# A change to a kernel

A Trainium2 kernel in raw Bass. Each change is traced through the code before it is run; then its result is given, and at the end why.

## The inputs

From the reference program:

~~~python
D_MODEL = 1024
BATCH = 1
SEQ = 256
DEPTH = 2
N_A_LAYERS = (DEPTH + 1) // 2
N_B_LAYERS = DEPTH - N_A_LAYERS
HEAD_DIM = 64
MEM_HEADS = 4
MEM_WIDTH = MEM_HEADS * HEAD_DIM
PRIMARY_WIDTH = D_MODEL - MEM_WIDTH
B_HEADS = PRIMARY_WIDTH // HEAD_DIM
CONV_CH = PRIMARY_WIDTH
CONV_WIDTH = 31
D_FF = 256 * ((8 * D_MODEL // 3 + 255) // 256)
MOBA_BLOCK = 256
MOBA_TOPK = 3
Q_CHUNK = 16
ROPE_THETA = 500000.0
ROPE_DIM = HEAD_DIM // 4
EPS = 1e-6
DEPTH_2 = 1
N_HEADS_A = 4
HEAD_DIM_A = 64
W_A = N_HEADS_A * 2 * HEAD_DIM_A
N_HEADS_B = 4
HEAD_DIM_B = D_MODEL // 8
W_B = N_HEADS_B * HEAD_DIM_B
CONV_W = 4
Q_BLOCK = 128
MLSTM_CHUNK = 64
N_IN = 4 * W_A + 5 * W_B + 2 * N_HEADS_B + 2 * D_MODEL
_drawn_inputs = setup_inputs
def setup_inputs(seed=0):
    out = dict(first_inputs(seed))
    for name, value in second_inputs(seed + 1).items():
        if name != "x":
            out[name + "_2"] = value
    return out
def setup_inputs(seed=0):
    import zlib
    import numpy as np
    out = dict(_drawn_inputs(seed))
    spreads = {}
    factors = {'ffn1_norm_g': 7.608,
     'mix_norm_g': 7.482,
     'mem_norm_g': 8.0,
     'mem_q_norm_g': 8.0,
     'mem_k_norm_g': 8.0,
     'ffn2_norm_g': 8.0,
     'a_ln_g': 48.816,
     'a_ln_b': 41.936,
     'kv_norm_g': 35.354,
     'k_norm_g': 35.449,
     'b_q_norm_g': 40.296,
     'norm_a_2': 197.76,
     'a_dw_bias': 8.0,
     'norm_pre_2': 8.0,
     'norm_post_2': 64.0,
     'b_if_2': 8.0,
     'conv_qk_2': 56.433,
     'lambda_qk_2': 8.0,
     'norm_b_2': 64.0,
     'w_a_2': 2.699,
     'w_b_2': 6.522}
    for name, (base, spread) in spreads.items():
        noise = np.random.default_rng([zlib.crc32(name.encode()), seed]).standard_normal(out[name].shape)
        drawn = base * np.exp(spread * noise) if base else spread * noise
        out[name] = __import__('jax').numpy.asarray(drawn.astype(out[name].dtype))
    for name, factor in factors.items():
        out[name] = (out[name] * factor).astype(out[name].dtype)
    return out
~~~

## The kernel

This version passes the check below. Parts that the changes do not touch are left out, as marked.

~~~python
from contextlib import ExitStack
import concourse.bass as bass
import numpy as np
from concourse import mybir
F32 = mybir.dt.float32
F32R = mybir.dt.float32r
BF16 = mybir.dt.bfloat16
I32 = mybir.dt.int32
ALU = mybir.AluOpType
ACT = mybir.ActivationFunctionType
AX = mybir.AxisListType.X
D = 1024
# ... lines 13 to 19 left out
SLOT = 1024
# ... lines 21 to 26 left out
SLOTS = 403
# ... lines 28 to 73 left out
    def __init__(self, sem, events, by=1):
        self.sem, self.by = sem, by
# ... lines 76 to 78 left out
    def now(self, event):
        assert self.events[self.n] == event, (self.events[self.n], event)
        self.n += 1
        return self.sem, self.by
    def at(self, event):
        return self.sem, self.value[event]
# ... lines 85 to 107 left out
    def ffn(which, l, mid=None):
# ... lines 109 to 159 left out
def buffers(nc, ctx):
    B = Space()
    def sb(name, shape, dt=F32, c=ctx):
        return c.enter_context(nc.sbuf_tensor(name, shape, dt))
    B.psum = ctx.enter_context(nc.psum_tensor("psum", [128, 8, 512], F32))
    B.bank = [B.psum[:, i, :] for i in range(8)]
    B.raw = sb("raw", [128, RAW, SLOT])
    B.whi = sb("whi", [128, SPLIT, SLOT + BESIDE], F32R)
    B.wlo = sb("wlo", [128, SPLIT, SLOT + BESIDE], F32R)
    B.acc = sb("acc", [128, 512])
    B.sqb = sb("sqb", [128, 2, 512])
    B.rowr = sb("rowr", [128, 2, S])
    B.identb = sb("identb", [128, 128], BF16)
# ... lines 173 to 176 left out
    B.maskb = sb("maskb", [128, 128], BF16)
    B.ident4 = sb("ident4", [128, 32])
    B.mhalf = sb("mhalf", [128, 16])
    x1, r1 = activations(1)
    B.x = [x0, x1]
    B.xh, B.xl = ([x[:, :, e, :] for x in (x0, x1)] for e in range(2))
    B.rh, B.rl = ([x[:, :, e, :] for x in (r0, r1)] for e in range(2))
    B.first = sb("first", [128, 80 + 8 * S])
    B.gcol = B.first[:, 0:80].rearrange("p (k g) -> p k g", k=8)
    B.hT = B.first[:, 80:80 + 8 * S].rearrange("p (k n) -> p k n", k=8)
    B.ident = sb("ident", [128, 128])
    B.ones = sb("ones", [128, 128])
    B.upper = sb("upper", [128, 128])
    B.alib = sb("alib", [128, 2, 4, S], BF16)
    B.hg = sb("hg", [128, 6, 64])
    B.small = sb("small", [128, 320])
    B.kTm = [sb(f"kTm{i}", [128, 2, S]) for i in range(2)]
    B.mkv2 = sb("mkv2", [128, 2, 2, 512])
    B.mkv = [B.mkv2[:, 0], B.mkv2[:, 1]]
    B.htmp = sb("htmp", [128, 2, 512])
    B.kblocks = [v.rearrange("p (a k t j) -> p a k t j", a=4, k=2, t=2) for v in (flat(B.kTm[1][:]), B.htmp[:, 0])]
# ... lines 198 to 209 left out
    B.mem = sb("memt", [128, 8, S], F32, mm)
    B.memr = B.mkv2[:].rearrange("p l t n -> p l (t n)")
    F0 = ffn_space(0)
    A = B.a = Space()
    mm.close()
    mx = ExitStack()
    A.taps = sb("taps", [128, 6, 35], F32, mx)
    A.tap4 = sb("tap4", [128, 4, 6, 8], F32, mx)
    A.w4 = sb("w4", [128, 5, 1024], F32, mx)
    A.hc = sb("hc", [128, 6, 32 + S], F32, mx)
    A.h4 = sb("h4", [128, 4, 4, 28 + S], F32, mx)
    A.cv = sb("cv", [128, 6, S], F32, mx)
    A.ln1 = sb("ln1", [128, 128], F32, mx)
    A.diag = sb("diag", [128, 2, 128], F32, mx)
    A.sg = sb("sgm", [128, 2, 512], F32, mx)
    A.gr = sb("grm", [128, 2, 512], F32, mx)
    A.qm = B.sqb[:, 0, :].rearrange("p (t n) -> p t n", t=2)
    A.sq = B.sqb[:, 1, :].rearrange("p (t n) -> p t n", t=2)
    A.qTm = B.acc[:].rearrange("p (k n) -> p k n", k=2)
    A.pbuf = [flat(B.htmp[:]), flat(A.sg[:])]
    A.ptbuf = [flat(A.gr[:]), flat(B.htmp[:])]
    mx.close()
    F1 = ffn_space(1)
    M = B.b = Space()
    kv = ExitStack()
    M.kT = sb("kT", [128, 6, S], F32, kv)
    M.vn = sb("vn", [128, 2, 768], F32, kv)
    M.cs = sb("cs", [128, 2, 2, 8], F32, kv)
    M.posi = sb("posi", [128, 2, 1], I32, kv)
    M.posf = sb("posf", [128, 2], F32, kv)
    M.freq = sb("freq", [128, 8], F32, kv)
    M.ang = sb("ang", [128, 2, 2, 8], F32, kv)
    M.rd = sb("rd", [128, 2, 2, 8], F32, kv)
    sb("even", [128, 20], F32, kv)
    F2 = ffn_space(2)
    mx = ExitStack()
    M.kn = sb("kn", [128, 2, 768], F32, mx)
    M.qn = sb("qn", [128, 2, D], F32, mx)
    M.rtmp = sb("rtmp1", [128, 2, 4, 96], F32, mx)
    M.qT = sb("qT", [128, 8, S], F32, mx)
    M.att = sb("att1", [128, 2, D], F32, mx)
    M.sq = M.att
    M.pbuf = [M.qn[:, 0, :], M.qn[:, 1, :], sb("pb1", [128, D], F32, mx), M.att[:, 0, :]]
    M.rwide = M.rtmp[:].rearrange("p t a b -> p (t a b)").rearrange("p (b n) -> p b n", n=S)
    M.kblocks = flat(M.qT[:])[:, 0:1536].rearrange("p (a k t j) -> p a k t j", a=4, k=6, t=2)
    M.obuf = M.att[:, 1, :].rearrange("p (b n) -> p b n", b=4)
    M.ptbuf = [flat(M.kn[:])[:, 0:D], sb("pt1", [128, D], F32, mx)]
    mx.close()
    kv.close()
    F3 = ffn_space(3)
    B.ffn = [F0, F1, F2, F3]
    T = B.t = Space()
    mx = ExitStack()
    T.va = sb("va", [128, 2, 512], F32, mx)
    T.vb = sb("vb", [128, 2, 512], F32, mx)
    T.zob = sb("zob", [128, 3, 2, 512], F32, mx)
    T.qk = sb("qk", [128, 8, 3 + S], F32, mx)
    T.qkc = sb("qkc", [128, 8, S], F32, mx)
    T.aq = sb("aq", [128, 8, S], F32, mx)
    T.ak = sb("ak", [128, 4, S], F32, mx)
    T.lam = sb("lam", [128, 8], F32, mx)
    T.gt = sb("gt", [128, 2, 8], F32, mx)
    T.gates = sb("gates", [128, 2, 64], F32, mx)
    T.bif = sb("bif", [128, 8], F32, mx)
    T.oa = sb("oa", [128, 2, 512], F32, mx)
    T.ob = sb("ob", [128, 2, 512], F32, mx)
    T.pbuf = sb("pb2", [128, 3, 512], F32, mx)
    T.ptbuf = sb("pt2", [128, 2, 256], F32, mx)
    T.wide = [flat(B.hT[:, 0:4, :]), flat(B.hT[:, 4:8, :]), flat(T.pbuf[:])[:, 0:1024]]
    T.wideT = [flat(T.ptbuf[:]), flat(T.pbuf[:])[:, 1024:1536]]
    T.ctap = T.ptbuf[:, 1, 0:32].rearrange("p (k t) -> p k t", t=4)
    T.lamr = T.ptbuf[:, 0, :].rearrange("p (a d) -> p a d", a=4)
    T.ga = flat(T.qk[:])[:, 0:2048].rearrange("p (a b) -> p a b", b=S)
    T.gb = T.aq
    T.nab = T.va
    T.gw = B.mkv2[:].rearrange("p l t n -> p (l t n)")[:, 0:256].rearrange("p (k n) -> p k n", k=8)
    T.blocks = [t.rearrange("p (q j) -> p q j", j=32)
                for t in (B.htmp[:, 0], B.htmp[:, 1], flat(B.kTm[0][:]), flat(B.kTm[1][:]))]
    T.xrow = [B.mkv2[:, t].rearrange("p t n -> p (t n)") for t in range(2)]
    mx.close()
    return B
def signals(nc, ctx):
    s = Space()
    def sig(name, events, by=1):
        return Signal(ctx.enter_context(nc.semaphore(name)), events, by)
    def steps(name):
        return Steps(ctx.enter_context(nc.semaphore(name)))
    T2 = range(2)
    P4 = range(4)
    ffn_pairs = [(f, p) for f in range(4) for p in range(PAIRS)]
    h_pairs = [(v, p) for v in range(7) for p in P4]
# ... lines 301 to 307 stand in the diff
    s.ld_pos, s.ld_ctap, s.ld_lam = sig("ld_pos", ["all"], 16), sig("ld_ctap", ["all"], 16), sig("ld_lam", ["all"], 16)
    s.ld_bif, s.ld_na, s.ld_nb = sig("ld_bif", ["all"], 16), sig("ld_na", ["all"], 16), sig("ld_nb", ["all"], 16)
    s.ld_gnp = sig("ld_gnp", ["all"], 16)
    s.ld_taps, s.ld_tap4 = sig("ld_taps", ["all"], 16), sig("ld_tap4", ["all"], 16)
    s.k_blocks = sig("mem_k_blocks_turned", T2)
    s.ld_kT = [sig(f"mem_kT{l}_moved", range(16), 16) for l in T2]
    s.kn_blocks = sig("moba_k_blocks_turned", T2)
    s.st_kn, s.ld_kn = sig("moba_k_out", range(8), 16), sig("moba_k_in", P4, 16)
    s.x_blocks = sig("x_blocks_turned", range(4))
    s.ld_rows = sig("x_rows_moved", range(16), 16)
    s.st_hc = sig("st_conv_in", range(3), 16)
    s.ld_h4 = sig("ld_conv_in", [(p, j) for p in range(3) for j in P4], 16)
    s.out_sp = sig("out_sp", range(2), 16)
    s.out_act = sig("out_act", range(2), 16)
    s.w4_first = sig("conv_weights_first", CONV_PE[:1])
    s.consts = sig("consts", ["ones", "ident", "upper", "identb", "mask", "half", "alib", "ident4"])
    s.fills = sig("fills", ["hc", "freq", "qk"])
    s.rstd = sig("rstd", [("n", 0), ("mem", 0), ("mem", 1), ("k0", 0), ("k0", 1), ("n", 1), ("qm", 0),
                          ("qm", 1), "ln", ("n", 2), ("k1", 0), ("k1", 1), ("n", 3), ("n", 4), ("kn", 0), ("kn", 1),
                          ("q", 0), ("q", 1), ("n", 5), ("n", 6), "ya", ("yb", 0), ("yb", 1),
                          ("out", 0)])
    s.pool_step = steps("pool_step")
    s.used = sig("slot_used", range(OUT2 + 4))
    s.pe_norm = sig("pe_norm", [(n, w) for n in range(7) for w in ("stat", "row") if w == "stat" or n in NORM_ROWS])
    s.pe_T = sig("pe_T", [(g, t, 0) for g in ("ya", "yb") for t in T2])
    s.pe_a = sig("pe_mix_a", ["qT", "mean", "var", "row"])
    s.pe_conv = sig("pe_conv", CONV_PE)
    s.pe_b = sig("pe_mix_b", [("qT", t, i) for t in T2 for i in T2])
    s.pe_c = sig("pe_mix_c", ["gt", "F"])
    s.zo0 = sig("zo_first_tile", range(3))
    s.att_s = sig("att_scores", jobs + jobs2)
    s.att_t = sig("att_turned", jobs + jobs2)
    s.att_v = sig("att_values", jobs + jobs2)
    s.tail = sig("out_sums", TAIL)
    s.hi = sig("w_hi", range(SLOTS))
    s.hi0 = sig("first_hi", range(2))
    gens = [("f0", c) for c in range(8)]
    gens += [(g, c) for g in ("mem0", "mem1") for c in range(8)]
    gens += [("m0", c) for c in range(8)]
    gens += [("o0", t, 0) for t in T2] + [("o0", c) for c in LN_ORDER]
    gens += [("f1", c) for c in range(8)]
    gens += [(g, 2 * p + j) for p in P4 for g in ("kv", "f2") for j in T2]
    gens += [("q", c) for c in range(8)]
    gens += [(g, c) for g in ("f3", "w2") for c in range(8)]
    gens += [(g, t, 0) for g in ("ya", "yb") for t in T2]
    gens += [("mg", c) for c in range(4)]
    s.x_hi = sig("x_hi", gens)
    s.x_lo = sig("x_lo", gens)
    s.recip_turned = sig("att_recip_turned", range(8))
    s.recip_wide = sig("att_recip_wide", range(8))
    s.o_hi, s.o_lo = sig("att_hi", range(8)), sig("att_lo", range(8))
    s.row = sig("norm_row", NORM_ROWS)
    s.sq = sig("squares", h_pairs)
    s.silu = sig("ffn_silu", ffn_pairs)
    s.g_hi = sig("ffn_hi", ffn_pairs)
    s.msq = sig("mem_squares", T2)
    s.a_sig = sig("conv_gate", range(3))
    s.cv_act = sig("conv_pe_out", CONV_PE)
    s.qm = sig("qm_rows", T2)
    s.kv = sig("mem_kv_rows", [(l, t) for l in T2 for t in T2])
    s.qT0 = sig("qT_mem", ["all"])
    s.mem_p = sig("mem_p", jobs[0:2])
    s.mem_pd = sig("mem_p_dve", ["half"])
    s.exp = sig("att_exp", jobs + jobs2)
    s.pt_act = sig("att_pT_act", jobs + jobs2)
    s.ln_sq = sig("ln_squares", range(6))
    s.hsq = sig("head_squares", [(k, t) for k in ("k0", "k1") for t in T2] + [("kn", t) for t in T2]
                + [(g, t) for t in T2 for g in ("q0", "q1")])
    s.sin = sig("rotary_sin", ["all"])
    s.rows_act = sig("rows_act", [("kn", 0), ("kn", 1), ("vn", 0), ("vn", 1)])
    s.qTb = sig("qT_moba", [(0, 0), (0, 1), (1, 0)])
    s.qTd = sig("qT_moba_dve", [(1, 1)])
    s.tap0 = sig("conv4_tap0", range(4))
    s.c_act = sig("mix_c_act", ["lam", "ln", ("qk", 0), ("qk", 1)])
    s.v_act = sig("v_rows_act", ["vb", "va"])
    s.ysq = sig("y_squares", [(k, j) for k in ("a", "b") for j in range(8)])
    s.zo_act = sig("zo_act", range(2))
    s.z_fn = sig("zo_fn", [1, 0, 2])
    s.expF = sig("mlstm_floor", P4)
    s.gab_act = sig("gab_sigmoid", range(4))
# ... lines 388 to 391 left out
    s.lo0 = sig("first_lo", ["half"])
# ... lines 393 to 419 left out
    s.rows_dve = sig("rows_dve", [(g, t) for t in T2 for g in ("q1", "q0")] + [("vn", 0), ("vn", 1)])
# ... lines 421 to 427 left out
    s.y = sig("y_rows", [(k, t) for k in ("ya", "yb") for t in T2])
# ... lines 429 to 431 left out
    s.fin = sig("out_rows", [(t, j) for t in T2 for j in T2])
    s.dve_step = steps("dve_step")
    return s
def conv_weights(B, c):
    A = B.a
    return (A.w4[:, CONV_PE.index(c), :].rearrange("p (g m n) -> p g m n", g=4, m=8), wide(A.tap4[:, :, c, :], 3, 32),
            wide(wide(B.ident4[:], 1, 8), 1, 4))
def tensor_engine(nc, B, s):
# ... lines 440 to 450 left out
        for n, (at, b) in enumerate(NORM):
# ... lines 452 to 484 left out
    def first_slots(x, banks):
        for slot in range(4):
            side(slot)
            h, l = weights(slot, 4, 256)
            for i in range(4):
# ... lines 490 to 498 left out
                if slot == 0 and i % 2:
                    pe.wait_ge(*(s.lo.at(0) if i == 3 else s.lo0.at("half")))
# ... lines 501 to 768 left out
    def mem_turn(i):
        pe.wait_ge(*s.mem_p.at(("a", i)))
        if i:
            pe.wait_ge(*s.mem_pd.at("half"))
# ... lines 773 to 1107 left out
def scalar_engine(nc, B, A, s):
# ... lines 1109 to 1113 left out
    def split_to(upto):
        while splits[0] <= min(upto, SLOTS - 1):
            i = splits[0]
            n = plan[i][2], plan[i][4]
            act.wait_ge(*s.w[i % RAW].at(i))
            if i >= SPLIT:
                act.wait_ge(*s.used.at(i - SPLIT))
            act.copy(held(hi_slot(B, i), *n), held(B.raw[:, i % RAW, :], *n)).then_inc(*s.hi.now(i))
            splits[0] += 1
    def use(slot, cap=SLOTS):
        side(slot)
        split_to(min(slot + AHEAD, cap))
    def side(slot):
        for n, (at, b) in enumerate(NORM):
            if slot == at + 2 and n in NORM_ROWS:
                norm_row(n, b)
        if slot == 5:
            first_loads()
        if slot == 12:
            mem_squares()
        if 14 <= slot < 22:
            mem_cols(0, slot - 14)
        if slot == MKV0 + 4:
            mem_rows(0, MKV0 + 3, 4)
        if slot in (34, 36):
            mem_key_squares(0, (slot - 34) // 2, B.sqb)
        if 36 <= slot < 44:
            mem_cols(1, slot - 36)
        if slot in (FFN[1] + 8, FFN[1] + 10):
            mem_key_squares(1, (slot - FFN[1] - 8) // 2, B.htmp)
        if slot == FFN[2]:
            act.wait_ge(*s.used.at(FFN[2] - 1))
            act.dma_start(MB.posi[:], A["positions"][0].rearrange("(t p o) -> p t o", p=128, o=1),
                          allow_slow_non_contiguous=True).then_inc(*s.ld_pos.now("all"))
        if slot == FFN[2] + 12:
            act.wait_ge(*s.ang.at("all"))
            act.activation(MB.cs[:], MB.ang[:], ACT.Sin).then_inc(*s.sin.now("all"))
    def norm_row(n, b):
        act.wait_ge(*s.pe_norm.at((n, "row")))
        act.copy(B.rowr[:, (n + 1) % 2, :], bank[b][:, 128:384]).then_inc(*s.row.now(n))
    def squares(v, p):
        pair = flat(hT[:, 2 * p:2 * p + 2, :])
        if p == 0:
            if v > 0:
                act.wait_ge(*s.h.at((v, 0)))
                act.wait_ge(*s.pe_norm.at((v - 1, "stat")))
            out = B.acc[:]
        elif (v, p) == (0, 3):
            out = B.htmp[:, 0, :]
        else:
            if p == 3:
                act.wait_ge(*s.acc.at((v, 1)))
            elif v > 0:
                act.wait_ge(*s.acc.at((v - 1, 3)))
            out = B.sqb[:, p % 2, :]
        act.activation(out, pair, ACT.Square).then_inc(*s.sq.now((v, p)))
    def prep(v, p, targets):
        if p == 0 and v > 0:
            squares(v, p)
        if v > 0 and p > 0:
            act.wait_ge(*s.h.at((v, p)))
        for gen, gi, x in targets:
            for c in (2 * p, 2 * p + 1):
                act.activation(x[:, c, :], hT[:, c, :], ACT.Copy, scale=gcol[:, c, gi:gi + 1]).then_inc(
                    *s.x_hi.now((gen, c)))
        if p > 0 and v > 0:
            squares(v, p)
    def turned(gen, tt, n, x, d0, banks):
        for i, c in enumerate(range(0, n, 4)):
            m = min(4, n - c)
            act.wait_ge(*s.pe_T.at((gen, tt, i)))
            act.copy(x[:, d0 + c:d0 + c + m, tt * 128:(tt + 1) * 128],
                     bank[banks[i % len(banks)]][:, 0:m * 128].rearrange("p (k n) -> p k n", k=m)).then_inc(
                *s.x_hi.now((gen, tt, i)))
    def start():
        act.wait_ge(*s.consts.at("ones"))
        act.activation(small[0:1, 319:320], B.ones[0:1, 0:1], ACT.Silu)
        def rounded(c):
            act.activation(xh[0][:, c, :], hT[:, c, :], ACT.Copy, scale=gcol[:, c, 0:1]).then_inc(*s.x_hi.now(("f0", c)))
        for i in range(4):
            act.wait_ge(*s.ld_x[i].at("all"))
            rounded(2 * i)
# ... lines 1196 to 1207 stand in the diff
                rounded(2 * i + 1)
                split_to(i)
        for p in range(3):
            squares(0, p)
            split_to(min(p + 3, AHEAD))
    def first_loads():
        for i, g in enumerate((A["mem_q_norm_g"][0], A["mem_k_norm_g"][0], A["mem_k_norm_g"][1], A["k_norm_g"],
                               A["b_q_norm_g"][0], A["mem_q_norm_g"][1])):
            act.dma_start(B.hg[:, i, :], rows128(g)).then_inc(*s.ld_hg.now(i))
        act.dma_start(B.memr, A["mem"][0].rearrange("(t p) d -> p t d", p=128)).then_inc(*s.ld_memr.now("all"))
        act.dma_start(B.mem[:], A["mem_cols"]).then_inc(*s.ld_mem.now("all"))
    def mem_squares():
        act.wait_ge(*s.ld_memr.at("all"))
        for tt in range(2):
            act.activation(B.memr[:, tt, :], B.memr[:, tt, :], ACT.Square,
                           accum_out=small[:, 312 + 2 * tt:313 + 2 * tt]).then_inc(*s.msq.now(tt))
    def mem_cols(l, c):
        if c == 0 and l == 0:
            act.wait_ge(*s.ld_mem.at("all"))
        elif c == 0:
            act.wait_ge(*s.used.at(MKV0 + 3))
        act.activation(rh[1][:, c, :], B.mem[:, c, :], ACT.Copy, scale=gcol[:, c, 8 + l:9 + l]).then_inc(
            *s.x_hi.now((f"mem{l}", c)))
    def ffn(f, targets):
        F = B.ffn[f]
        v = (1, 3, 4, 6)[f]
        def gate_fn(p):
            r = F.gr[:, p % 2, :]
            act.wait_ge(*s.gate.at((f, p)))
            act.activation(r, r, ACT.Silu).then_inc(*s.silu.now((f, p)))
        def up_rounded(p):
            act.wait_ge(*s.mul.at((f, p)))
            act.copy(F.gh[:, 2 * p:2 * p + 2, :], in_pairs(F.pr[:, p % 2, :])).then_inc(*s.g_hi.now((f, p)))
        for p in range(PAIRS):
            if f == 0 and p == LATE:
                for i in range(4):
                    use(MKV0 + i)
            for i in range(4):
                if i == 0 and p == 2:
                    if f == 0:
                        gate_fn(0)
                        gate_fn(1)
                    up_rounded(0)
                if i == 1 and p > 1:
                    up_rounded(p - 1)
                if f == 0 and p == 0 and i == 1:
                    squares(0, 3)
                if i == 3 and p == 1 and f:
                    gate_fn(0)
                if i == 3 and p and (f or p > 1):
                    gate_fn(p)
                use(up_slot(f, p) + i)
        for p in range(4):
            for i in range(6):
                if p == 0 and i == 1:
                    up_rounded(PAIRS - 1)
                use(down_slot(f, p) + i)
            prep(v, p, targets)
    def conv_out(c):
        if c == CONV_PE[0]:
            act.wait_ge(*s.ld_taps.at("all"))
        act.wait_ge(*s.pe_conv.at(c))
        act.activation(MA.cv[:, c, :], bank[6 + CONV_PE.index(c) % 2][:, 0:S], ACT.Identity,
                       bias=MA.taps[:, c, 32:33]).then_inc(*s.cv_act.now(c))
    def mix_a():
        def conv_gate(p):
            if p == 2:
                act.wait_ge(*s.hc.at(0))
            act.wait_ge(*s.a_r.at(p))
            act.activation(MA.sg[:, p % 2, :], MA.gr[:, p % 2, :], ACT.Sigmoid).then_inc(*s.a_sig.now(p))
        for p in range(3):
            for i in range(4):
                if i == 0 and p == 1:
                    conv_gate(0)
                if i == 1 and p == 1:
                    query_out()
                if i == 3 and p == 2:
                    query_turned()
                    conv_out(1)
                use(a_slot(p) + i)
# ... lines 1288 to 1489 left out
    def second():
        act.wait_ge(*s.used.at(QK2 - 1))
        act.dma_start(MC.ctap[:], A["short_taps"]).then_inc(*s.ld_ctap.now("all"))
        act.dma_start(MC.ptbuf[:, 0, :], rows128(A["lambda_qk_2"].rearrange("a b d -> (a b d)"))).then_inc(
            *s.ld_lam.now("all"))
        act.dma_start(MC.bif[:], rows128(A["b_if_2"][0])).then_inc(*s.ld_bif.now("all"))
# ... lines 1496 to 1545 left out
        act.dma_start(MC.nab[:, 0, :], rows128(A["norm_a_2"][0])).then_inc(*s.ld_na.now("all"))
        act.dma_start(MC.nab[:, 1, :], rows128(A["norm_b_2"][0])).then_inc(*s.ld_nb.now("all"))
# ... lines 1548 to 1571 left out
        act.dma_start(flat(MC.zob[:, 0]), rows128(A["norm_post_2"][0])).then_inc(*s.ld_gnp.now("all"))
# ... lines 1573 to 1630 left out
def vector_engine(nc, B, s):
# ... lines 1632 to 1636 left out
    def split_to(upto):
        while splits[0] <= min(upto, SLOTS - 1):
# ... lines 1639 to 1641 left out
            if i == GATE2:
                dve.tensor_tensor(MC.gw[:, :, 0:8], held(B.raw[:, i % RAW, :], *n), wide(gcol[:, :, 7], 2, 8),
                                  ALU.mult).then_inc(*s.lo.now(i))
            else:
                dve.tensor_tensor(held(lo_slot(B, i), *n), held(B.raw[:, i % RAW, :], *n),
# ... lines 1647 to 1652 left out
        for n, (at, b) in enumerate(NORM):
# ... lines 1654 to 1749 left out
    def start():
# ... lines 1751 to 1759 left out
        dve.tensor_tensor(l[:, 0:512], B.raw[:, 0, 0:512], h[:, 0:512].bitcast(F32),
                          ALU.subtract).then_inc(*s.lo0.now("half"))
        rest_of(1)
        dve.wait_ge(*s.hi.at(0))
        dve.tensor_tensor(l[:, 512:1024], B.raw[:, 0, 512:1024], h[:, 512:1024].bitcast(F32),
# ... lines 1765 to 1949 left out
        dve.tensor_tensor(part, part, MA.cv[:, 0, :], ALU.add).then_inc(*s.cv_sum.now("all"))
# ... lines 1951 to 1991 left out
    def mem_weights():
        dve.wait_ge(*s.rsum.at(("a", 1)))
        p = MA.pbuf[1][:, 2 * S:4 * S].rearrange("p (q n) -> p q n", q=2)
        dve.tensor_tensor(p, p, wide(small[:, 190:192], 2, S), ALU.mult).then_inc(*s.mem_pd.now("half"))
# ... lines 1996 to 2036 left out
        dve.tensor_scalar(MB.ang[:], MB.ang[:], 3.1415925, -3.1415925, ALU.min, ALU.max).then_inc(*s.ang.now("all"))
# ... lines 2038 to 2453 left out
def gpsimd_engine(nc, B, s):
# ... lines 2455 to 2459 left out
    def constants():
# ... lines 2461 to 2472 left out
        pool.memset(B.mhalf[:], -0.5).then_inc(*s.consts.now("half"))
# ... lines 2474 to 2503 left out
    pool.wait_ge(*s.consts.at("half"))
# ... lines 2505 to 2558 left out
    g2 = (1.0 - LAM_INIT) ** 2
    pool.wait_ge(*s.ysq.at(("a", 7)))
    step(pool.tensor_scalar(small[:, 208:216], small[:, 200:208], 1.0 / (128 * g2), EPS / g2, ALU.mult, ALU.add))
    pool.tensor_tensor(small[:, 208:216], small[:, 208:216], B.mhalf[:, 0:8], ALU.pow).then_inc(*s.rstd.now("ya"))
    for tt in range(2):
        pool.wait_ge(*s.ysq.at(("b", 4 * tt + 3)))
        rstd(("yb", tt), small[:, 216 + 4 * tt:220 + 4 * tt], small[:, 224 + 4 * tt:228 + 4 * tt], 128, 4)
    for tt in range(2):
        ss, r = small[:, 240 + 4 * tt:242 + 4 * tt], small[:, 242 + 4 * tt:243 + 4 * tt]
        pool.wait_ge(*s.fsq.at((tt, 0)))
        step(pool.tensor_scalar(r, ss[:, 0:1], 1.0, EPS, ALU.mult, ALU.add))
        pool.wait_ge(*s.fsq.at((tt, 1)))
        t = pool.tensor_tensor(r, ss[:, 1:2], r, ALU.add)
        if tt == 0:
            step(t)
            pool.tensor_tensor(r, r, B.mhalf[:, 0:1], ALU.pow).then_inc(*s.rstd.now(("out", 0)))
        else:
            t.then_inc(*s.out_rest.now("last"))
def sync_engine(nc, B, A, s):
    sp = nc.sync
    MA = B.a
    def conv_loads():
        sp.wait_ge(*s.x_lo.at(("mem1", 7)))
        sp.dma_start(MA.taps[:], A["conv_taps"]).then_inc(*s.ld_taps.now("all"))
        sp.dma_start(MA.tap4[:], A["conv_taps_by_four"]).then_inc(*s.ld_tap4.now("all"))
    def conv_copies(p):
        n = 28 + S
        sp.wait_ge(*s.hc.at(p))
        sp.dma_start(B.conv_mem[p].rearrange("b c n -> c b n"), MA.hc[:, 2 * p:2 * p + 2, :]).then_inc(*s.st_hc.now(p))
        sp.wait_ge(*s.st_hc.at(p))
        if p == 2:
            sp.wait_ge(*s.pe_conv.at(1))
        src = B.conv_mem[p].rearrange("b (g c) n -> c (b g) n", c=32)
        for q in range(4):
            blocks = MA.h4[32 * q:32 * q + 32, (3, 0, 2)[p]:(4, 2, 4)[p]].rearrange("p b g n -> p (b g) n")
            sp.dma_start(blocks, src[:, 0 if p else 4:8, q:q + n]).then_inc(*s.ld_h4.now((p, q)))
    def input_cols(i):
        ends = (0, 80 + 2 * S, 80 + 4 * S, 80 + 6 * S, 80 + 8 * S)
        q = slice(ends[i], ends[i + 1])
        sp.dma_start(B.first[:, q], A["gains_and_x"][:, q]).then_inc(*s.ld_x[i].now("all"))
    def rows_move(q):
        a, b = q // 4, q % 4
        if q == 0:
            sp.wait_ge(*s.x_blocks.at(3))
        rows = B.mkv2[32 * b:32 * b + 32].rearrange("p t a n -> p (t a n)").rearrange("p (q f) -> p q f", f=128)
        sp.dma_start(rows[:, :, 32 * a:32 * a + 32], B.t.blocks[b][32 * a:32 * a + 32]).then_inc(*s.ld_rows.now(q))
    def mem_keys_move(l, q):
        a, b = q // 4, q % 4
        if q == 0:
            sp.wait_ge(*s.k_blocks.at(l))
            if l == 1:
                sp.wait_ge(*s.ld_kT[0].at(15))
        keys = B.kTm[l][32 * a:32 * a + 32].rearrange("p k (t n) -> p (k t) n", t=2)
        sp.dma_start(keys[:, :, 32 * b:32 * b + 32],
                     B.kblocks[l][32 * b:32 * b + 32, a].rearrange("p k t j -> p (k t) j")).then_inc(*s.ld_kT[l].now(q))
    def keys_out(tt):
        sp.wait_ge(*s.kn_blocks.at(tt))
        for b in range(4):
            sp.dma_start(B.key_mem[:, tt::2, b], B.b.kblocks[32 * b:32 * b + 32, :, :, tt, :].rearrange(
                "p a k j -> p (a k) j")).then_inc(*s.st_kn.now(4 * tt + b))
    input_cols(0)
    for j, (_, _, nk, _, n) in enumerate(weight_plan()):
        if j in (1, 2, 3):
            input_cols(j)
        if j == 56:
            conv_loads()
        if j in (89, 92, 95):
            conv_copies((89, 92, 95).index(j))
        for l, j0 in ((0, 57), (1, FFN[1] + 27)):
            if j0 <= j < j0 + 16:
                mem_keys_move(l, j - j0)
        if j in (QLIN + 12, QLIN + 13):
            keys_out(j - QLIN - 12)
        if j == QLIN + 15:
            sp.wait_ge(*s.st_kn.at(7))
            for a in range(4):
                sp.dma_start(flat(B.b.kT[:])[32 * a:32 * a + 32], B.key_mem[:, 12 * a:12 * a + 12].rearrange(
                    "i r b j -> i (r b j)")).then_inc(*s.ld_kn.now(a))
        if ZO2 + 10 <= j < ZO2 + 26:
            rows_move(j - ZO2 - 10)
# ... lines 2639 to 2647 stand in the diff
        sp.wait_ge(*s.fin.at((tt, 1)))
        sp.dma_start(B.out[0, tt * 128:(tt + 1) * 128, 512:1024],
                     flat(B.t.qkc[:])[:, tt * 1024 + 512:(tt + 1) * 1024]).then_inc(*s.out_sp.now(tt))
    sp.wait_ge(*s.out_act.at(1))
    sp.wait_ge(*s.out_sp.at(1))
def program(nc, A, out):
    with ExitStack() as ctx:
        B = buffers(nc, ctx)
        B.out = out
        B.conv_mem = nc.dram_tensor("conv_mem", (3, 2, 128, 32 + S), F32, kind="Internal").ap()
        B.key_mem = nc.dram_tensor("key_mem", (32, 48, 4, 32), F32, kind="Internal").ap()
        s = signals(nc, ctx)
        tensor_engine(nc, B, s)
        scalar_engine(nc, B, A, s)
        vector_engine(nc, B, s)
        gpsimd_engine(nc, B, s)
        sync_engine(nc, B, A, s)
_INS = ['mem', 'positions', 'mem_q_norm_g', 'mem_k_norm_g', 'k_norm_g', 'b_q_norm_g', 'norm_post_2', 'b_if_2',
        'lambda_qk_2', 'norm_a_2', 'norm_b_2']
def in_cols(rows):
    a = np.asarray(rows)
    return a.reshape(a.shape[0], -1, 128).transpose(2, 1, 0)
def laid_out(inputs):
    def get(name):
        return np.asarray(inputs[name])
    gains = [get("ffn1_norm_g")[0], get("mix_norm_g")[0], get("ffn2_norm_g")[0], get("kv_norm_g"), get("ffn1_norm_g")[1],
             get("mix_norm_g")[1], get("ffn2_norm_g")[1], get("norm_pre_2")[0], get("mem_norm_g")[0], get("mem_norm_g")[1]]
    kernel31 = get("a_dw_kernel")[0, :, 0, :]
    none = np.zeros_like(kernel31[:1])
    taps = in_cols(np.concatenate([kernel31, none, get("a_dw_bias"), get("a_ln_g"), get("a_ln_b")]))
    by_four = taps[:, :, 0:32].reshape(4, 32, 6, 8, 4).transpose(4, 1, 0, 2, 3).reshape(128, 4, 6, 8)
    slots = np.zeros((SLOTS, 128, SLOT), np.float32)
    for i, (source, k0, nk, c0, n) in enumerate(weight_plan()):
        parts = source if isinstance(source[0], tuple) else (source,)
        to = slots[i, :, 0:nk * max(n, 128)].reshape(128, len(parts), nk // len(parts), max(n, 128))[:, :, :, 0:n]
        for e, (name, l) in enumerate(parts):
            w, m = get(name) if l is None else get(name)[l], nk // len(parts)
            to[:, e] = w[k0 * 128:(k0 + m) * 128, c0:c0 + n].reshape(m, 128, n).transpose(1, 0, 2)
    return {"slots": slots, "mem_cols": in_cols(get("mem")[0]),
            "gains_and_x": np.concatenate([in_cols(v).reshape(128, -1) for v in (np.stack(gains), get("x")[0])], 1),
            "conv_taps": taps, "conv_taps_by_four": by_four, "short_taps": in_cols(get("conv_qk_2")[0])}
def kernel(**inputs):
    import numpy as _np
    import concourse.bacc as _bacc
    from concourse import mybir as _mybir
    from concourse.bass_utils import run_bass_kernel_spmd as _run
    nc = _bacc.Bacc("TRN2", target_bir_lowering=False, num_devices=1)
    arrays, args = {}, {}
    given = {name: inputs[name] for name in _INS}
    given.update(laid_out(inputs))
    for name, value in given.items():
        a = _np.ascontiguousarray(value)
        arrays[f"in_{name}"] = a
        args[name] = nc.dram_tensor(f"in_{name}", a.shape, _mybir.dt.from_np(a.dtype), kind="ExternalInput").ap()
    out = nc.dram_tensor("out_0", (1, S, D), _mybir.dt.float32, kind="ExternalOutput").ap()
    program(nc, args, out)
    r = _run(nc, [arrays], core_ids=[0])
    return r.results[0]["out_0"]
~~~

## The check

Each version is built for the chip and then run in the instruction-level simulator with its race detector on. The run must end, and the outputs must be finite and agree with the reference within bounds. A version can fail by a data race, a semaphore race, a deadlock, NaN or inf, wrong values, a read of memory that it has not written, or a refusal by the build. The simulator fills memory that was never written with NaN and refuses most reads of bytes that still belong to an earlier tile.

## Change 1, to the kernel above

~~~diff
--- before.py
+++ after.py
@@ -301,7 +301,7 @@
     jobs = [("a", i) for i in range(2)] + [("b", i) for i in range(8)]
     jobs2 = [(k, g) for k in ("d", "m") for g in P4]
     s.w = [sig(f"w_in{i}", range(i, SLOTS, RAW), 16) for i in range(RAW)]
-    s.w_half = sig("w_first_half", ["all"], 16)
+    s.w_half = sig("w_first_half", T2, 16)
     s.ld_x = [sig(f"ld_x{i}", ["all"], 16) for i in range(4)]
     s.ld_hg = sig("ld_head_gains", range(6), 16)
     s.ld_mem, s.ld_memr = sig("ld_mem", ["all"], 16), sig("ld_mem_rows", ["all"], 16)
@@ -1196,12 +1196,12 @@
             if i < 2:
                 if i:
                     rounded(3)
-                act.wait_ge(*(s.w[1].at(1) if i else s.w_half.at("all")))
+                act.wait_ge(*s.w_half.at(i))
                 h, r = hi_slot(B, i), B.raw[:, i, :]
                 act.copy(h[:, 0:512], r[:, 0:512]).then_inc(*s.hi0.now(i))
                 if i == 0:
                     rounded(1)
-                    act.wait_ge(*s.w[0].at(0))
+                act.wait_ge(*s.w[i].at(i))
                 act.copy(h[:, 512:1024], r[:, 512:1024]).then_inc(*s.hi.now(i))
                 splits[0] += 1
             else:
@@ -2639,9 +2639,9 @@
         if j >= RAW:
             sp.wait_ge(*s.lo.at(j - RAW))
         m = nk * max(n, 128)
-        if j == 0:
-            sp.dma_start(B.raw[:, 0, 0:512], A["slots"][0, :, 0:512]).then_inc(*s.w_half.now("all"))
-            sp.dma_start(B.raw[:, 0, 512:1024], A["slots"][0, :, 512:1024]).then_inc(*s.w[0].now(0))
+        if j < 2:
+            sp.dma_start(B.raw[:, j, 0:512], A["slots"][j, :, 0:512]).then_inc(*s.w_half.now(j))
+            sp.dma_start(B.raw[:, j, 512:1024], A["slots"][j, :, 512:1024]).then_inc(*s.w[j].now(j))
             continue
         sp.dma_start(B.raw[:, j % RAW, 0:m], A["slots"][j, :, 0:m]).then_inc(*s.w[j % RAW].now(j))
     for tt in range(2):
~~~

### Trace

1. Hunks in order.
 - `signals`: `s.w_half` goes from one event `"all"` to events `T2` (0 and 1), still one semaphore with `by` 16.
 - `start` on the scalar queue: both `i = 0` and `i = 1` now wait on `s.w_half.at(i)` before copying columns 0:512, and on `s.w[i].at(i)` before copying columns 512:1024.
 - `sync_engine`: slot 1 is loaded in two halves like slot 0, so `B.raw[:, 1, 0:512]` increments `w_half` and `B.raw[:, 1, 512:1024]` increments `w[1]`.

2. Names and counts. `T2 = range(2)` is defined earlier in `signals`. `at(event)` returns a fixed value per event; with `by` 16 the values are 16 for event 0 and 32 for event 1. On the sync queue `now(0)` then `now(1)` are called in order for j = 0 and j = 1, so the assertion in `now` holds. `s.w[1]` has events `range(1, SLOTS, RAW)`, whose first is 1, so `s.w[1].now(1)` is legal and counts 16 once. After `continue`, the general load is skipped for j = 1, so there is no double load or double count. The totals are reachable: 32 on `w_half`, 16 on `w[0]`, 16 on `w[1]`. No hang comes from the counts.

3. Does slot 1 carry exactly 1024 columns? `first_slots` takes `weights(slot, 4, 256)` for slots 0 to 3, so m = 4 * 256 = 1024. Two halves of 512 cover it, and both stay inside a `SLOT` of 1024. The host array has the same 1024 columns. Every byte later read is written.

4. Slot 1 as consumed. The scalar copy of `r[:, 0:512]` waits for `w_half` >= 32, which needs every increment of both half loads. The copy of `r[:, 512:1024]` waits for `w[1]` >= 16, and nothing else raises that semaphore at this time. `hi0.now(1)` and `hi.now(1)` follow these copies on the same engine. Slot 1 is therefore covered completely. The Vector lines behind `rest_of(1)` are left out, and the verdict does not use them.

5. Slot 0, first half. The wait is `act.wait_ge(*s.w_half.at(0))`, that is `w_half` >= 16. Which increments can reach 16? The sync queue issues, in order: `input_cols(0)`; raw 0 low half (`w_half` +16); raw 0 high half (`w[0]` +16); `input_cols(1)`; raw 1 low half (`w_half` +16); raw 1 high half (`w[1]` +16). Between the first and second `w_half` loads is there a wait? `if j >= RAW` does not apply at j = 1, since `B.raw[:, i, :]` with i = 1 is a separate slot. `input_cols` and the `j == 1` path have no `wait_ge`. Thus both loads can be in flight on one semaphore.

6. Could queue order close this? The Trainium skill's DMA page says a load is spread over up to 16 engines that finish independently, each posting +1, and that completion is not FIFO per issuing engine. It names this exact case: with two DMAs in flight sharing one semaphore, a wait meant for the first may pass on early increments of the second. With 128 partitions, k = 16: for instance 15 engines finish the slot 0 half, one lags, and one fast engine finishes its part of the slot 1 half. The sum is 16 while 8 partitions of `B.raw[:, 0, 0:512]` are still unwritten.

7. Does an earlier scalar wait cover it? At i = 0 `rounded(0)` follows `s.ld_x[0].at("all")`, which only concerns `B.first`. `s.w[0].at(0)` is waited after the copy of `h[:, 0:512]`. Nothing before the copy requires the whole slot 0 low half. In the version before, `w_half` had a single producer, and the threshold 16 meant exactly that load.

8. Other shared DMA semaphores, compared. `st_kn` and `out_sp` are waited at the last event (`at(7)`, `at(1)`), where the full total is unambiguous; `st_hc` is waited by the issuing queue itself before the next load. The `w_half` wait at 16 of a possible 32 has neither closure.

9. Weighing. The one fault is the ambiguous threshold at `s.w_half.at(0)`. It is structural: two unordered DMAs can meet one wait, whatever timing the run happens to show. The resulting early read of raw slot 0 would also be a data race or a read of unwritten memory, but the wait is met before the read. The forecast is a semaphore race reported on `w_first_half`.

Verdict before the run: it fails with a semaphore race (chance of passing: 7 in 100).

### Result

The version failed with a semaphore race.

~~~text
SemaphoreRace: Activation (I-10741) waits for semaphore $107 w_first_half >= 16, which can be met by SP (I-15243) (incremented it to 16) and also by SP (I-15246) (incremented it to 32): on hardware the wait may pass after either.
~~~

## Trying a fix

Steps 5 and 6 found it: `w_first_half` >= 16 on the Activation queue is `s.w_half.at(0)`, and the SP increments to 16 and to 32 are the low-half loads of slots 0 and 1. A repair can give each load its own semaphore, as `s.ld_x` does; a wait between the loads would delay the second.

~~~diff
--- before.py
+++ after.py
@@ -302,5 +302,5 @@
     jobs2 = [(k, g) for k in ("d", "m") for g in P4]
     s.w = [sig(f"w_in{i}", range(i, SLOTS, RAW), 16) for i in range(RAW)]
-    s.w_half = sig("w_first_half", T2, 16)
+    s.w_half = [sig(f"w_first_half{i}", [i], 16) for i in T2]
     s.ld_x = [sig(f"ld_x{i}", ["all"], 16) for i in range(4)]
     s.ld_hg = sig("ld_head_gains", range(6), 16)
@@ -1197,5 +1197,5 @@
                 if i:
                     rounded(3)
-                act.wait_ge(*s.w_half.at(i))
+                act.wait_ge(*s.w_half[i].at(i))
                 h, r = hi_slot(B, i), B.raw[:, i, :]
                 act.copy(h[:, 0:512], r[:, 0:512]).then_inc(*s.hi0.now(i))
@@ -2641,5 +2641,5 @@
         m = nk * max(n, 128)
         if j < 2:
-            sp.dma_start(B.raw[:, j, 0:512], A["slots"][j, :, 0:512]).then_inc(*s.w_half.now(j))
+            sp.dma_start(B.raw[:, j, 0:512], A["slots"][j, :, 0:512]).then_inc(*s.w_half[j].now(j))
             sp.dma_start(B.raw[:, j, 512:1024], A["slots"][j, :, 512:1024]).then_inc(*s.w[j].now(j))
             continue
~~~

Each low-half load now has one semaphore with a single producer, so a count of 16 means that this load has landed. The high halves keep `s.w[0]` and `s.w[1]`. One more semaphore is allocated; the message numbers `w_first_half` 107 and the core has 256, but the left-out signals hide the exact total. A left-out line that uses `s.w_half`, or a Vector read of slot 1 that leans on the old order, is the smaller remaining risk. Chance of passing: 88 in 100.

The patched version passed the check.

The pass confirms that one semaphore per low-half load removes the reported race, and that the extra semaphore fits. The patch cures the fault: each count of 16 now has one producer, and no order is added between the loads. It gives up one more semaphore and keeps both half loads of slot 1. A semaphore for each load is not the only repair: a wait for the first load's completion before the second is issued would also order the increments. The three edits were tested only together, and the patched version was not run on a chip.

## Why change 1 failed

The rule that decides the case is that a DMA's completion is not FIFO per issuing engine, so where two DMAs in flight share a semaphore, a wait for less than their full total does not show that the first has landed; it comes from the Trainium skill's DMA page. Event 1 waits for the full total and is unambiguous. Before the change these lines were protected because only slot 0 used `w_half`.

On a chip. By the DMA page, early engines of the second load can fill the count while part of `B.raw[:, 0, 0:512]` has not landed.

The trace in hindsight. Steps 5 and 6 decided it: no wait between the two `w_half` loads, and the skill's rule that a second DMA can fill the first one's count. Step 7 rightly ruled out an earlier covering wait.

The stale read of steps 6 and 9 is the consequence of the same fault, not a second one; the patched version does not have it. Step 4 set aside the left-out lines behind `rest_of(1)`. Step 5 took slots 0 and 1 as separate; the value of `RAW` is not printed, but `s.w[1]` and `B.raw[:, i, :]` with i = 1 need it to be at least 2.

To carry over. When another DMA is put on a semaphore, check every wait below the new total: unless something orders the second DMA's issue after that wait or after the first's completion, give each in-flight load its own semaphore or wait for the full total.
